# A change to a kernel

A Trainium2 kernel in Tile for eight cores. Each change is traced through the code before it is run; then its result is given, and at the end why.

## The inputs

From the reference program:

~~~python
D_MODEL = 2048
BATCH = 1
SEQ = 256
DEPTH = 1
GRID_W = 64
CTX_LEN = 256
F_WIDTH = D_MODEL // 2
F_GROUPS = 4
F_GW = F_WIDTH // F_GROUPS
M_HEADS = 8
M_WIDTH = D_MODEL // 2
M_DV = M_WIDTH // M_HEADS
M_DK = M_DV // 2
QK_WIDTH = 2 * M_HEADS * M_DK
N_GATES = 4 * M_HEADS
PROJ_WIDTH = F_WIDTH + QK_WIDTH + M_WIDTH + M_WIDTH + N_GATES
MIX_WIDTH = F_WIDTH + M_WIDTH
CHUNK = 64
CONV_K = 3
N_KEYS = 128
N_EXPERTS = N_KEYS * N_KEYS
PEER_HEADS = 8
PEER_TOPK = 16
PEER_QDIM = 256
PEER_BLOCK = 128
N_MOD = 6
EPS = 1e-6
kernel_name = 'hybrid_fnet_mlstm_peer_dit'
_drawn_inputs = setup_float32
def setup_float32(seed: int = 0) -> dict:
    key = jax.random.key(0)
    ks = jax.random.split(key, 20)
    nrm = lambda k, shape, s: jax.random.normal(k, shape, jnp.float32) * s
    L, D = DEPTH, D_MODEL
    f_bias = jnp.linspace(3.0, 6.0, M_HEADS, dtype=jnp.float32)
    i_bias = jnp.zeros((M_HEADS,), jnp.float32)
    gate_base = jnp.concatenate([i_bias, f_bias, i_bias, f_bias])
    return {
        'x': nrm(ks[0], (BATCH, SEQ, D), 1.0),
        'c': nrm(ks[1], (BATCH, D), 1.0),
        'ctx': nrm(ks[2], (BATCH, CTX_LEN, D), 1.0),
        'c_ctx': nrm(ks[3], (D,), 1.0),
        'w_mod': nrm(ks[4], (L, D, N_MOD * D), 0.5 * D ** -0.5),
        'b_mod': nrm(ks[5], (L, N_MOD * D), 0.02),
        'g_norm_mix': 1.0 + nrm(ks[6], (L, D), 0.02),
        'g_norm_ffn': 1.0 + nrm(ks[7], (L, D), 0.02),
        'w_in': nrm(ks[8], (L, D, PROJ_WIDTH), D ** -0.5),
        'b_gate': gate_base + nrm(ks[9], (L, N_GATES), 0.1),
        'conv_qk': nrm(ks[10], (L, CONV_K, CONV_K, QK_WIDTH), 1.0 / CONV_K),
        'g_fourier': 1.0 + nrm(ks[11], (L, F_WIDTH), 0.02),
        'g_mlstm': 1.0 + nrm(ks[12], (L, M_WIDTH), 0.02),
        'w_out': nrm(ks[13], (L, MIX_WIDTH, D), MIX_WIDTH ** -0.5),
        'w_query': nrm(ks[14], (L, D, PEER_HEADS * PEER_QDIM), D ** -0.5),
        'sub_keys': nrm(ks[15], (L, PEER_HEADS, 2, N_KEYS, PEER_QDIM // 2), (PEER_QDIM // 2) ** -0.5),
        'expert_u': nrm(ks[16], (L, N_EXPERTS, D), D ** -0.5),
        'expert_v': nrm(ks[17], (L, N_EXPERTS, D), 1.0),
        'g_final': 1.0 + nrm(ks[18], (D,), 0.02),
    }
def setup_float32(seed=0):
    import zlib
    import numpy as np
    out = dict(_drawn_inputs(seed))
    spreads = {}
    factors = {'g_norm_mix': 3.939,
     'g_fourier': 46.945,
     'g_mlstm': 74.277,
     'g_final': 23.292,
     'g_norm_ffn': 12.7}
    for name, (base, spread) in spreads.items():
        noise = np.random.default_rng([zlib.crc32(name.encode()), seed]).standard_normal(out[name].shape)
        drawn = base * np.exp(spread * noise) if base else spread * noise
        out[name] = __import__('jax').numpy.asarray(drawn.astype(out[name].dtype))
    for name, factor in factors.items():
        out[name] = (out[name] * factor).astype(out[name].dtype)
    return out
def setup_inputs():
    return {k: jnp.asarray(v).astype(jnp.bfloat16) for k, v in setup_float32(0).items()}
~~~

## The kernel

This version passes the check below. Parts that the changes do not touch are left out, as marked.

~~~python
import numpy as np
import concourse.bass as bass
import concourse.tile as tile
from concourse import mybir
F32 = mybir.dt.float32
BF = mybir.dt.bfloat16
U32 = mybir.dt.uint32
ALU = mybir.AluOpType
ACT = mybir.ActivationFunctionType
AX = mybir.AxisListType
N_CORES = 8
D = 2048
KT = 16
EPS = 1e-6
EXP_LN_SET = 6
GROUPS = [list(range(N_CORES))]
# ... lines 17 to 22 stand in the diff
        "w_query": (None, None, ALL),
        "sub_keys": (None, ALL, None, None, None),
        "g_norm_mix": (None, ALL),
        "g_norm_ffn": (None, ALL),
        "g_final": (ALL,),
        "g_mlstm": (None, ALL),
        "g_fourier": (None, ("core_a", "core_b")),
    }
def _constants():
# ... lines 32 to 46 left out
    for r in range(8):
        c0 = (r % 2) * 128
# ... lines 49 to 56 left out
def kernel(tc: tile.TileContext, ins: dict, outs: list) -> None:
# ... lines 58 to 60 left out
    bf_d = nc.inline_tensor(bfc, name="c_bf")
    tok_d = nc.inline_tensor(tokc, name="c_tok")
    sel_d = nc.inline_tensor(selc, name="c_sel")
    pid = nc.sync.partition_id()
    sync = nc.sync
    V, S, T, G = nc.vector, nc.scalar, nc.tensor, nc.gpsimd
    def load_tables():
        return S.add_instruction(
            mybir.InstLoadActFuncSet(
                name=nc.get_next_instruction_name(), engine=mybir.EngineType.Activation,
                ins=[], outs=[], act_func_set_id=EXP_LN_SET,
# ... lines 72 to 83 left out
    bulk, gate = [], []
    def load(out_, in_, depth=3):
        d = sync.dma_start(out=out_, in_=in_)
        after(d, *gate, bulk[-depth] if len(bulk) >= depth else None)
        bulk.append(d)
    def pe_order():
        return tc.manual_schedule(engines={mybir.EngineType.PE})
    def exchange(dst, src, **kw):
        with tc.collective(replica_groups=GROUPS, shared_outs=[dst], sems=1) as cc:
            inc = cc.remote_dma_broadcast_einops(dst, src, remote_sem=cc.sems[0], **kw)
            cc.wait_inc(cc.sems[0], inc, acquire=[dst])
    from contextlib import ExitStack
    with ExitStack() as top:
        AR = top.enter_context(tc.sbuf_pool(name="arena", bufs=1))
        P = top.enter_context(tc.sbuf_pool(name="persist", bufs=1))
        E = L = P
        U0, V0, W0 = 0, 65536, 131072
        def at(off, shape, dtype, name):
            return AR.tile(shape, dtype, name=name, tag=name, offset=off)
        M0 = V0 + 53 * 1024
# ... lines 104 to 106 left out
        def ps(shape, dtype=F32, tag="g"):
            return PS.tile(shape, dtype, name="psg", tag=tag)
        def pt():
            return PT.tile([128, 8, 128], BF, name="ptr", tag="tr")
        def pts(shape):
            return PT.tile(shape, F32, name="ptr", tag="tr")
        def pt32():
            return PT.tile([128, 256], F32, name="ptr", tag="tr")
        def pu(shape, dtype=F32):
            return PU.tile(shape, dtype, name="psu", tag="u")
        def warm(n):
            w_ = pu([128, 512])
            for _ in range(n):
                T.matmul(w_[:], cb[:, 0:128], cb[:, 0:512], start=True, stop=True)
        cf = P.tile([128, 7 * 128], F32, name="cf")
        cb = P.tile([128, 512], BF, name="cb")
        chant = P.tile([128, 1024], BF, name="chant")
        ctok = P.tile([128, 2, 256], BF, name="ctok")
        csel = P.tile([128, 8], F32, name="csel")
# ... lines 126 to 129 left out
        one1 = P.tile([128, 1], F32, name="one1")
        colp = P.tile([128, 18], F32, name="colp")
        modsb = P.tile([128, 6, 2, 2], F32, name="modsb")
        gz = P.tile([128, 2], F32, name="gz")
        wo = at(W0 + 28672, [128, KT, 256], BF, "wo")
        wq = at(W0 + 36864, [128, KT, 256], BF, "wq")
        uu = [at(U0 + 4096 * i, [128, D], BF, f"uu{i}") for i in range(KT)]
# ... lines 137 to 139 left out
        idf, tri, mask = cf[:, 0:128], [cf[:, 128:256], cf[:, 256:384]], None
        mwide = [cf[:, 384:640], cf[:, 640:896]]
        mdiag = [cf[:, 384:512], cf[:, 768:896]]
        idb, iota = cb[:, 0:128], cb[:, 128:256]
        chan = chant[:].rearrange("p (a b c) -> p a b c", a=2, b=2)
        wmod = ins["w_mod"][0].rearrange("(k p) n -> p k n", p=128)
        win = ins["w_in"][0].rearrange("(k p) n -> p k n", p=128)
        if True:
            xo = at(V0, [128, 4, 256], BF, "xo")
            rowc = E.tile([32, 128], BF, name="rowc")
            rowp = E.tile([18, 128], BF, name="rowp")
# ... lines 151 to 163 stand in the diff
            def wm_parts(seg):
                wm[seg] = at(W0 + WM[seg], [128, KT, 256], BF, f"wm{seg}")
                src = wmod[:, :, bass.ds(pid * 256 + seg * 2048, 256)]
# ... lines 167 to 181 stand in the diff
            G.dma_start(out=bg[:], in_=ins["b_gate"][0].partition_broadcast(128))
            gfb = at(W0 + 27904, [128, 256], BF, "gfb")
            G.dma_start(out=gfb[:], in_=ins["g_final"][:].partition_broadcast(128))
            G.dma_start(out=gml[:], in_=ins["g_mlstm"][0].partition_broadcast(128))
            wvgo = at(V0 + 32768, [128, KT, 288], BF, "wvgo")
            wqk = at(V0 + 41984, [128, KT, 128], BF, "wqk")
            load(wvgo[:, :, 128:160], win[:, :, 4096:4128], depth=3)
            load(wqk[:, :, 0:64], win[:, :, bass.ds(pid * 64 + 1024, 64)], depth=3)
            load(wqk[:, :, 64:128], win[:, :, bass.ds(pid * 64 + 1536, 64)], depth=3)
# ... lines 191 to 223 left out
            def mod_seg(seg):
                pm = pts([128, 2, 2])
                for m in range(2):
                    for k in range(KT):
                        last = T.matmul(
                            pm[:, m, :], wm[seg][:, k, m * 128 : (m + 1) * 128], csil[:, k, :],
                            start=(k == 0), stop=(k == KT - 1),
                        )
                V.tensor_tensor(
                    modsb[:, seg], pm[:], bmod[:, seg, :].unsqueeze(2).to_broadcast([128, 2, 2]), ALU.add
                )
                return last
# ... lines 236 to 242 stand in the diff
                ccol = E.tile([128, 32], F32, name="ccol")
                V.tensor_copy(ccol[:], tp[:, 0, 0:32])
                cexp = E.tile([128, 32], F32, name="cexp")
                S.activation(cexp[:], ccol[:], ACT.Exp, scale=-1.0)
                V.tensor_scalar_add(cexp[:], cexp[:], 1.0)
                V.reciprocal(cexp[:], cexp[:])
                csil = E.tile([128, KT, 2], BF, name="csil")
# ... lines 250 to 255 left out
                tp = pt()
# ... lines 257 to 260 left out
                tp = pt()
# ... lines 262 to 269 left out
                tp = pt()
# ... lines 271 to 273 left out
                gmix, gffn, gfou = colp[:, 12:14], colp[:, 14:16], colp[:, 16:18]
# ... lines 275 to 282 left out
                rs = E.tile([128, 4], F32, name="rs")
                V.tensor_reduce(ss[:], ssg[:].rearrange("p r j -> p j r"), AX.X, ALU.add)
                S.activation(rs[:], ss[:], ACT.Ln, scale=1.0 / D, bias=eps[:])
                S.activation(rs[:], rs[:], ACT.Exp, scale=-0.5)
                for j in range(4):
                    V.tensor_scalar_mul(xn[:, j, :], xo[:, j, :], rs[:, j : j + 1])
                tpm = [pu([128, 4, 128], BF) for m in range(2)]
                for m in range(2):
                    for j in range(4):
                        T.transpose(tpm[m][:, j, :], xn[:, j, m * 128 : (m + 1) * 128], idb)
# ... lines 293 to 299 stand in the diff
                        if v:
# ... lines 301 to 317 stand in the diff
            load(wf[:], win[:, :, bass.ds((pid >> 1) * 256, 256)], depth=5)
            load(chant[:], bf_d[:, 512:1536], depth=5)
            load(ctok[:], tok_d[bass.ds(pid, 1), :, :].rearrange("o p (a n) -> (o p) a n", a=2), depth=5)
            load(wvgo[:, :, 160:288], win[:, :, bass.ds(pid * 128 + 3072, 128)], depth=5)
            keyr = E.tile([128, 2, 128], BF, name="keyr")
            load(keyr[:], ins["sub_keys"][0, 0].rearrange("a n d -> n a d"))
            wo_s = ins["w_out"][0].rearrange("(k p) n -> p k n", p=128)
            wq_s = ins["w_query"][0].rearrange("(k p) n -> p k n", p=128)
            def load_u(*ii):
                for i in ii:
                    d = sync.dma_start_transpose(
                        out=uu[i][:].rearrange("p (k c) -> p k c", c=128), in_=ins["expert_u"][0, i * 128 : (i + 1) * 128, :]
# ... lines 330 to 344 stand in the diff
            so = at(M0 + 7808, [128, 2, 128], F32, "so")
            qkp = at(M0, [128, 6, 66], BF, "qkp")
            qkc = at(M0 + 832, [128, 258], BF, "qkc")
            V.memset(qkp[:], 0.0)
            V.memset(qkc[:], 0.0)
            pq = pu([128, 512])
# ... lines 351 to 366 stand in the diff
                    T.matmul(
                        pv[:], hTk(k, t * 128, (t + 1) * 128), wvgo[:, k, 0:128], start=(k == 0), stop=(k == KT - 1),
                    )
                S.copy(vx[:, t, 0:128], pv[:])
            u2 = at(M0 + 3712, [128, 2, 256], BF, "u2")
            pf = [pu([128, 256]) for J in range(2)]
            def fproj(J, ks):
                for k in ks:
                    T.matmul(
# ... lines 376 to 385 stand in the diff
                gsel = at(M0 + 7296, [128, 16, 8], F32, "gsel")
                V.tensor_tensor(
                    gsel[:], gall[:].rearrange("p t (g h) -> p (t g) h", h=8),
                    csel[:].unsqueeze(1).to_broadcast([128, 16, 8]), ALU.mult,
                )
                gt = E.tile([128, 16], F32, name="gt")
                V.tensor_reduce(gt[:], gsel[:], AX.X, ALU.add)
                g4 = gt[:].rearrange("p (t d s) -> p t d s", t=4, d=2)
                igate, fgate = g4[:, :, :, 0], g4[:, :, :, 1]
                lf = E.tile([128, 4, 2], F32, name="lf")
# ... lines 396 to 464 left out
                silu_s = S.activation(ee[:], ee[:], ACT.Exp, scale=-1.0)
# ... lines 466 to 472 left out
                flo = E.tile([128, 2, 2], F32, name="flo")
                V.tensor_tensor(flo[:], pmc[:], bcol[:, :, 2:4], ALU.add)
                S.activation(flo[:], flo[:], ACT.Exp, scale=-1.0)
                ex = at(V0, [128, 2, 4, 256], BF, "ex")
                for d in range(2):
                    for t in range(2):
                        S.activation(ex[:, d, t, :], cm[:, d, :], ACT.Exp, scale=-1.0, bias=acol[:, d, t : t + 1])
                    tw, td = (2, 3) if d == 0 else (3, 2)
                    o = (1 - d) * 128
# ... lines 482 to 488 stand in the diff
                    hp = slice(64 * (t // 2), 64 * (t // 2) + 64)
                    T.matmul(pS[:], qk_[hp, 1, (t % 2) * 128 : (t % 2) * 128 + 128], qk_[hp, 0, :], start=True, stop=True)
                    for d in range(2):
                        if t < 2 or (t == 2) == (d == 0):
                            sl = slice(0, 256)
                        else:
                            sl = slice((1 - d) * 128, (1 - d) * 128 + 128)
                        V.scalar_tensor_tensor(pw[:, d, t, sl], pS[:, sl], 0.125, ex[:, d, t, sl], ALU.mult, ALU.mult)
# ... lines 497 to 499 left out
                yb = E.tile([128, 2, 128], BF, name="yb")
                hh = at(M0 + 6272, [128, 2, 128], F32, "hh")
                h4 = at(V0 + 8192, [128, 2, 2, 128], F32, "h4")
                sm = E.tile([128, 2], F32, name="sm")
                rm = E.tile([128, 2], F32, name="rm")
                den = E.tile([128, 2, 2], F32, name="den")
                pn = ps([128, 2, 2, 128])
                pden = ps([128, 2, 2])
                for J in range(2):
                    for d in range(2):
                        tiles = [0, 1] + ([2] if J == 0 else [2, 3]) if d == 0 else [0, 1] + ([2, 3] if J == 0 else [3])
                        for i, t in enumerate(tiles):
                            w_ = pw[:, d, t, J * 128 : (J + 1) * 128]
# ... lines 513 to 538 stand in the diff
                V.tensor_tensor(h4[:], pn[:], den[:].unsqueeze(3).to_broadcast([128, 2, 2, 128]), ALU.mult)
                V.tensor_tensor(hh[:], h4[:, :, 0, :], h4[:, :, 1, :], ALU.add)
                jk = E.tile([128, 128], F32, name="jk")
                for J in range(2):
# ... lines 543 to 558 stand in the diff
                S.activation(sf[:], sf[:], ACT.Ln, scale=1.0 / 256, bias=eps[:])
# ... lines 560 to 598 stand in the diff
                zs = P.tile([128, 2, 260], BF, name="zs")
                sq = L.tile([128, 2, 256], BF, name="sq")
# ... lines 601 to 617 stand in the diff
                        x1T[:, m, :], px[m][:], modsb[:, 2, m, 0:1], xTown[:, m, :], ALU.mult, ALU.add
                    )
                    V.tensor_scalar_mul(zs[:, m, 0:256], x1T[:, m, :], gz[:, m : m + 1])
                    S.activation(sq[:, m, :], x1T[:, m, :], ACT.Square)
                pss = ps([128, 2])
# ... lines 623 to 629 left out
                zm = [at(W0 + 4160 * m, [128, 8, 260], BF, f"zm{m}") for m in range(2)]
                ss_all = L.tile([128, 8, 2], F32, name="ss_all")
                with tc.collective(replica_groups=GROUPS, shared_outs=[zm[0][:], zm[1][:], ss_all[:]], sems=3) as cc:
                    incs = [
                        cc.remote_dma_broadcast_einops(dst[:], src, remote_sem=cc.sems[i], repeat="R p f -> S p R f")
                        for i, (dst, src) in enumerate(((zm[0], zs[:, 0, :]), (zm[1], zs[:, 1, :]), (ss_all, ssl[:])))
# ... lines 636 to 656 stand in the diff
                for i in (14, 15):
                    load(uu[i][:], ins["expert_u"][0, i * 128 : (i + 1) * 128, :])
                pq = [ps([128, 257]) for a in range(2)]
                def qpart(m):
                    for a in range(2):
                        for r in range(8):
                            k = 2 * r + m
                            T.matmul(
                                pq[a][:], wq[:, k, a * 128 : (a + 1) * 128], zm[m][:, r, 0:257],
# ... lines 666 to 765 left out
            for J in range(2):
                pid_ = ps([16, 3, 128])
                for c in range(3):
                    T.transpose(pid_[:, c, :], pack[:, J, c, :], idf)
                V.tensor_copy(
                    idx[:, :, :, J * 16 : J * 16 + 16], pid_[:].rearrange("p c (s t) -> p s c t", s=8)
                )
            hk = L.tile([128, 96], F32, name="hk")
# ... lines 774 to 780 stand in the diff
                    r, h = n // 2, n % 2 * 8
# ... lines 782 to 787 stand in the diff
                pg = ps([128, 4, 128])
                o1 = at(W0 + 1024 * (t0 // 4 % 4), [128, 4, 128], BF, f"o1_{t0}")
                o2 = at(W0 + 4096 + 1024 * (t0 // 4 % 4), [128, 4, 128], BF, f"o2_{t0}")
                for t in range(t0, t0 + 4):
                    O = G if t % 4 == 3 else V
                    O.tensor_scalar(o1[:, t - t0, :], iota, hk3[:, 0, t : t + 1], hk3[:, 2, t : t + 1], ALU.is_equal, ALU.mult)
                    O.tensor_scalar(o2[:, t - t0, :], iota, hk3[:, 1, t : t + 1], None, ALU.is_equal)
                    T.matmul(pg[:, t - t0, :], o2[:, t - t0, :], o1[:, t - t0, :], start=True, stop=True)
                S.copy(
# ... lines 797 to 800 left out
            for h in range(2):
                after(G.memset(grecv[:, h, 0, 0, 0:1], 0.0), released)
            with tc.collective(replica_groups=GROUPS, shared_outs=[grecv[:, 0], grecv[:, 1]], sems=2) as cc:
                incs = [
                    cc.remote_dma_broadcast_einops(
                        grecv[:, h].rearrange("p r i t -> p r (i t)"), gsend[:, h].rearrange("p r i t -> p r (i t)"),
                        remote_sem=cc.sems[h], rearrange="R p S f -> S p R f",
                    )
                    for h in range(2)
                ]
# ... lines 811 to 823 stand in the diff
                if n == 8:
                    with tc.issue_after(mm.ins):
                        transpose_u(14, 15)
                pa = pu([128, 257])
                for m in range(2):
                    for r in range(8):
                        k = 2 * r + m
                        mm = T.matmul(
                            pa[:], uu[i][:, k * 128 : (k + 1) * 128], h2[:, m, r, 0:257],
                            start=(k == 0), stop=(k == KT - 1),
                        )
                S.copy(ubias[:, i : i + 1], pa[:, 256:257])
                last = S.activation(ag[:, i, :], pa[:, 0:256], ACT.Gelu_apprx_tanh, bias=ubias[:, i : i + 1])
            for h in range(2):
                for i in UO:
# ... lines 839 to 845 stand in the diff
            osend, orecv, frecv, fsend = [], [], [], []
            for c, (J, c0, w) in enumerate(chunks):
                osend.append(at(U0 + 4096 * c, [128, 8, w], BF, f"osend{c}"))
                orecv.append(at(U0 + 12288 + 4096 * c, [128, 8, w], BF, f"orecv{c}"))
                frecv.append(at(U0 + 24576 + 4224 * c, [128, 8, w + 2], BF, f"frecv{c}"))
                fsend.append(at(U0 + 37248 + 544 * c, [128, w + 2], BF, f"fsend{c}"))
            def partial(c, r):
                J, c0, w = chunks[c]
                po = pu([128, w])
                for n, i in enumerate(UO):
                    T.matmul(
                        po[:], ag[:, i, J * 128 : (J + 1) * 128], vv[r][:, i, c0 : c0 + w], start=(n == 0), stop=(n == KT - 1)
                    )
                if r % 2:
# ... lines 860 to 881 stand in the diff
                for c in cs:
                    w = chunks[c][2]
                    V.tensor_reduce(
                        st[:, 0:1], frecv[c][:].bitcast(F32)[:, :, w // 2 : w // 2 + 1].rearrange("p r o -> p o r"), AX.X, ALU.add
                    )
                    if c != cs[-1]:
                        V.tensor_scalar(st[:, 1:2], st[:, 0:1], 1.0 / D, EPS, ALU.mult, ALU.add)
                        base = st[:, 1:2]
                S.activation(st[:, 0:1], st[:, 0:1], ACT.Ln, scale=1.0 / D, bias=base)
                S.activation(st[:, 0:1], st[:, 0:1], ACT.Exp, scale=-0.5)
                for e, (r0, r1, q) in enumerate(((0, 6, sync), (6, 8, S))):
                    ob = at(U0 + 43776 + 4096 * J + 3072 * e, [128, r1 - r0, 256], BF, f"ob{J}{e}")
                    for c in cs:
                        _, c0, w = chunks[c]
                        src = frecv[c][:, r0:r1, 0:w]
                        if e:
                            S.activation(ob[:, :, c0 : c0 + w], src, ACT.Copy, scale=st[:, 0:1])
                        else:
                            V.tensor_scalar_mul(ob[:, :, c0 : c0 + w], src, st[:, 0:1])
                    q.dma_start(
# ... lines 902 to 931 stand in the diff
~~~

## The check

Each version is built for the chip and then run in the instruction-level simulator with its race detector on. The run must end, and the outputs must be finite and agree with the reference within bounds. A version can fail by a data race, a semaphore race, a deadlock, NaN or inf, wrong values, a read of memory that it has not written, or a refusal by the build. The simulator fills memory that was never written with NaN and refuses most reads of bytes that still belong to an earlier tile. Tile gives a tile its slot at its first write; tiles of one tag take their slots in the order in which the code first writes them, while other ready work may be reordered; a deadlock over slots is found when the kernel is built.

## Change 1, to the kernel above

~~~diff
--- before.py
+++ after.py
@@ -17,6 +17,8 @@
 ALL = ("core_a", "core_b", "hbm")
 def input_shard_spec():
     return {
+        "x": (None, None, ALL),
+        "ctx": (None, None, ALL),
         "expert_u": (None, ALL, None),
         "expert_v": (None, ALL, None),
         "w_out": (None, None, ALL),
@@ -151,13 +153,12 @@
             rowv = E.tile([9, 128], BF, name="rowv")
             bg = E.tile([128, 32], BF, name="bg")
             gml = E.tile([128, 128], BF, name="gml")
+            for j, n in enumerate(("ctx", "x")):
+                S.dma_start(out=xo[:, 2 * j : 2 * j + 2, :], in_=ins[n][0].rearrange("(j p) n -> p j n", p=128))
+            S.dma_start(out=cb[:], in_=bf_d[:, 0:512])
             S.dma_start(out=rowc[0:16, :], in_=ins["c"][0].rearrange("(k p) -> k p", p=128))
             S.dma_start(out=rowc[16:32, :], in_=ins["c_ctx"][:].rearrange("(k p) -> k p", p=128))
-            S.dma_start(out=cb[:], in_=bf_d[:, 0:512])
             own = bass.ds(pid * 256, 256)
-            sync.dma_start(out=xo[:, 0:2, :], in_=ins["ctx"][0].rearrange("(j p) n -> p j n", p=128)[:, :, own])
-            sync.dma_start(out=xo[:, 2:4, :], in_=ins["x"][0].rearrange("(j p) n -> p j n", p=128)[:, :, own])
-            sync.dma_start(out=csel[:], in_=sel_d[bass.ds(pid, 1), :, :].rearrange("o p h -> (o p) h"))
             conv = ins["conv_qk"][0].rearrange("a b n -> (a b) n")
             wm = [None] * 6
             WM = [8192, 0, 16384, 8192, 0, -8192]
@@ -167,15 +168,16 @@
                 return [(wm[seg][:, h : h + 8, :], src[:, h : h + 8, :]) for h in (0, 8)]
             first = wm_parts(1) + wm_parts(0)
             load(*first[0])
-            sync.dma_start(out=rowv[:, 0:64], in_=conv[:, bass.ds(pid * 64, 64)])
-            sync.dma_start(out=rowv[:, 64:128], in_=conv[:, bass.ds(pid * 64 + 512, 64)])
             sync.dma_start(
                 out=rowp[0:12, :],
                 in_=ins["b_mod"][0].rearrange("(s n) -> s n", s=6)[:, own].rearrange("s (m p) -> s m p", m=2),
             )
             load(*first[1])
-            load(*first[2], depth=4)
-            load(*first[3], depth=4)
+            sync.dma_start(out=rowv[:, 0:64], in_=conv[:, bass.ds(pid * 64, 64)])
+            sync.dma_start(out=rowv[:, 64:128], in_=conv[:, bass.ds(pid * 64 + 512, 64)])
+            load(*first[2], depth=5)
+            load(*first[3], depth=5)
+            sync.dma_start(out=csel[:], in_=sel_d[bass.ds(pid, 1), :, :].rearrange("o p h -> (o p) h"))
             G.dma_start(out=rowp[12:14, :], in_=ins["g_norm_mix"][0].rearrange("(m p) -> m p", p=128))
             G.dma_start(out=rowp[14:16, :], in_=ins["g_norm_ffn"][0].rearrange("(m p) -> m p", p=128))
             G.dma_start(out=rowp[16:18, :], in_=ins["g_fourier"][0].rearrange("(m p) -> m p", p=128))
@@ -236,7 +238,7 @@
             diag = at(V0 + 4096, [128, 9, 192], BF, "diag")
             xn = at(V0 + 2048, [128, 4, 256], BF, "xn")
             hs = at(V0 + 12288, [128, 2, 512], BF, "hs")
-            hTm = [at(V0 + 16384 + 8192 * m, [128, 8, 512], BF, f"hT{m}") for m in range(2)]
+            hTq = [[at(V0 + 16384 + 8192 * m + 4096 * q, [128, 8, 256], BF, f"hT{m}{q}") for q in range(2)] for m in range(2)]
             with pe_order():
                 tp = pt()
                 T.transpose(tp[:, 0, 0:32], rowc[:], cb[0:32, 0:32])
@@ -293,7 +295,7 @@
                 mod_first(0, (1,))
                 warm(10)
                 for m in range(2):
-                    for v in (0, 1):
+                    for v in (1, 0):
                         dst = hs[:, m, 256 - 256 * v : 512 - 256 * v]
                         src = tpm[m][:, 2 - 2 * v : 4 - 2 * v, :].rearrange("p j c -> p (j c)")
                         sc_, sh_ = pk[:, m, v : v + 1], modsb[:, 0, m, v : v + 1]
@@ -301,17 +303,21 @@
                             S.activation(dst, src, ACT.Identity, scale=sc_, bias=sh_)
                         else:
                             V.tensor_scalar(dst, src, sc_, sh_, ALU.mult, ALU.add)
-            with tc.collective(replica_groups=GROUPS, shared_outs=[hTm[0][:], hTm[1][:]], sems=2) as cc:
+            parts = [(m, q) for m in range(2) for q in range(2)]
+            with tc.collective(replica_groups=GROUPS, shared_outs=[hTq[m][q][:] for m, q in parts], sems=4) as cc:
                 incs = [
-                    cc.remote_dma_broadcast_einops(hTm[m][:], hs[:, m, :], remote_sem=cc.sems[m], repeat="R p f -> S p R f")
-                    for m in range(2)
+                    cc.remote_dma_broadcast_einops(
+                        hTq[m][q][:], hs[:, m, 256 * q : 256 * q + 256], remote_sem=cc.sems[i], repeat="R p f -> S p R f"
+                    )
+                    for i, (m, q) in enumerate(parts)
                 ]
-                for m in range(2):
-                    cc.wait_inc(cc.sems[m], incs[m], acquire=[hTm[m][:]])
+                for i, (m, q) in enumerate(parts):
+                    cc.wait_inc(cc.sems[i], incs[i], acquire=[hTq[m][q][:]])
             jnk = E.tile([1, 8], F32, name="jnk")
-            gate[:] = [G.tensor_copy(jnk[0:1, 0:1], hTm[0][0:1, 0, 0:1])]
+            gate[:] = [G.tensor_copy(jnk[0:1, 0:1], hTq[0][0][0:1, 0, 0:1])]
             def hTk(k, c0, c1):
-                return hTm[k % 2][:, k // 2, c0:c1]
+                q = c0 // 256
+                return hTq[k % 2][q][:, k // 2, c0 - 256 * q : c1 - 256 * q]
             KO = list(range(0, KT, 2)) + list(range(1, KT, 2))
             load(wvgo[:, :, 0:128], win[:, :, bass.ds(pid * 128 + 2048, 128)], depth=5)
             wf = at(V0 + 46080, [128, KT, 256], BF, "wf")
@@ -330,15 +336,21 @@
                     )
                     after(d, *gate, bulk[-3])
                     bulk.append(d)
+            for h in (0, 8):
+                load(wo[:, h : h + 8, :], wo_s[:, h : h + 8, :])
             for o_, i_ in wm_parts(2):
                 load(o_, i_)
             for o_, i_ in wm_parts(4) + wm_parts(3):
                 load(o_, i_)
             for h in (0, 8):
-                load(wo[:, h : h + 8, :], wo_s[:, h : h + 8, :])
-            for h in (0, 8):
                 load(wq[:, h : h + 8, :], wq_s[:, h : h + 8, :])
-            load_u(0)
+            def transpose_u(*ii):
+                for i in ii:
+                    for h in range(2):
+                        tp = pu([128, 8, 128], BF)
+                        for k in range(8):
+                            T.transpose(tp[:, k, :], uu[i][:, (h * 8 + k) * 128 : (h * 8 + k + 1) * 128], idb)
+                        S.copy(uu[i][:, h * 1024 : h * 1024 + 1024], tp[:].rearrange("p k c -> p (k c)"))
             vx = at(M0 + 8832, [128, 4, 130], BF, "vx")
             V.memset(vx[:, :, 128:129], 1.0)
             gall = at(M0 + 9888, [128, 4, 32], F32, "gall")
@@ -351,16 +363,19 @@
             pa = ps([33, 512])
             V.memset(pa[:], 0.0)
             pg4 = ps([128, 4, 32])
-            def gates(m):
+            def gates(m, q):
                 for k in KO[8 * m : 8 * m + 8]:
-                    for t in range(4):
+                    for t in (2 * q, 2 * q + 1):
                         T.matmul(
                             pg4[:, t, :], hTk(k, t * 128, (t + 1) * 128), wvgo[:, k, 128:160],
                             start=(k == KO[0] and t == 0), stop=(k == KO[-1] and t == 3),
                         )
-            def qkproj(m):
+            def qkproj(m, q):
                 for k in KO[8 * m : 8 * m + 8]:
-                    T.matmul(pq[:], wqk[:, k, :], hTk(k, 0, 512), start=(k == KO[0]), stop=(k == KO[-1]))
+                    T.matmul(
+                        pq[:, q * 256 : q * 256 + 256], wqk[:, k, :], hTk(k, q * 256, q * 256 + 256),
+                        start=(k == KO[0] and q == 0), stop=(k == KO[-1] and q == 1),
+                    )
             def vproj(t):
                 pv = pu([128, 128])
                 for k in range(KT):
@@ -376,10 +391,20 @@
                         pf[J][:], hTk(k, 256 + J * 128, 384 + J * 128), wf[:, k, :],
                         start=(k == 0), stop=(k == KT - 1),
                     )
+            def oproj(J):
+                po = pu([128, 128])
+                for k in range(KT):
+                    T.matmul(
+                        po[:], hTk(k, 256 + J * 128, 384 + J * 128), wvgo[:, k, 160:288],
+                        start=(k == 0), stop=(k == KT - 1),
+                    )
+                V.tensor_scalar_max(so[:, J, :], po[:], -40.0)
             with pe_order():
-                for m in range(2):
-                    gates(m)
-                    qkproj(m)
+                for m, q in parts[:3]:
+                    gates(m, q)
+                    qkproj(m, q)
+                gates(1, 1)
+                qkproj(1, 1)
                 V.tensor_tensor(gall[:], pg4[:], bg[:].unsqueeze(1).to_broadcast([128, 4, 32]), ALU.add)
                 S.copy(qkc[:, 1:257], pq[:, 0:256])
                 S.copy(qkp[:, 1:5, 1:65], pq[:, 256:512].rearrange("p (r c) -> p r c", r=4))
@@ -482,7 +507,8 @@
                     S.activation(ex[:, d, tw, :], lw[d][:], ACT.Exp, bias=acol[:, d, tw : tw + 1])
                     S.activation(ex[:, d, td, o : o + 128], ld[d][:], ACT.Exp, bias=acol[:, d, td : td + 1])
                 vproj(0)
-                fproj(0, range(KT))
+                oproj(0)
+                oproj(1)
                 pw = at(V0 + 4096, [128, 2, 4, 256], BF, "pw")
                 for t in range(4):
                     pS = ps([128, 256])
@@ -513,26 +539,10 @@
                             se = dict(start=(i == 0), stop=(i == len(tiles) - 1))
                             T.matmul(pn[:, J, d, :], w_, vx[:, t, 0:128], **se)
                             T.matmul(pden[:, J, d : d + 1], w_, vx[:, t, 128:129], **se)
-                fproj(1, range(KT))
-                for J in range(2):
-                    with tc.issue_after(silu_s.ins):
-                        S.copy(u2[:, J, :], pf[J][:])
-                def oproj(J):
-                    po = pu([128, 128])
-                    for k in range(KT):
-                        T.matmul(
-                            po[:], hTk(k, 256 + J * 128, 384 + J * 128), wvgo[:, k, 160:288],
-                            start=(k == 0), stop=(k == KT - 1),
-                        )
-                    V.tensor_scalar_max(so[:, J, :], po[:], -40.0)
-                oproj(0)
-                zf = at(M0 + 4736, [128, 2, 256], BF, "zf")
-                for a in range(2):
-                    pz = pu([128, 256])
-                    for J in range(2):
-                        T.matmul(pz[:], u2[:, J, a * 128 : (a + 1) * 128], ctok[:, J, :], start=(J == 0), stop=(J == 1))
-                    S.copy(zf[:, a, :], pz[:])
-                oproj(1)
+                S.activation(so[:], so[:], ACT.Exp, scale=-1.0)
+                S.activation(so[:], so[:], ACT.Ln, bias=one1[:])
+                S.activation(so[:], so[:], ACT.Exp, scale=-1.0)
+                V.tensor_tensor(so[:], so[:], gml[:].unsqueeze(1).to_broadcast([128, 2, 128]), ALU.mult)
                 V.scalar_tensor_tensor(den[:], pden[:], -1.0, flo[:].rearrange("p d j -> p j d"), ALU.mult, ALU.max)
                 V.tensor_tensor(den[:], den[:], pden[:], ALU.max)
                 V.reciprocal(den[:], den[:])
@@ -543,16 +553,31 @@
                     S.activation(jk[:], hh[:, J, :], ACT.Square, accum_out=sm[:, J : J + 1])
                 S.activation(rm[:], sm[:], ACT.Ln, scale=1.0 / 128, bias=eps[:])
                 S.activation(rm[:], rm[:], ACT.Exp, scale=-0.5)
+                for J in range(2):
+                    V.scalar_tensor_tensor(yb[:, J, :], hh[:, J, :], rm[:, J : J + 1], so[:, J, :], ALU.mult, ALU.mult)
+                fproj(0, range(KT))
+                S.copy(u2[:, 0, :], pf[0][:])
+                fproj(1, range(0, 12))
+                tp = pt()
+                for J in range(2):
+                    T.transpose(tp[:, J, :], yb[:, J, :], idb)
+                ymT = E.tile([128, 256], BF, name="ymT")
+                V.tensor_copy(ymT[:], tp[:, 0:2, :].rearrange("p a c -> p (a c)"))
+                zf = at(M0 + 4736, [128, 2, 256], BF, "zf")
+                pz = [pu([128, 256]) for a in range(2)]
+                for a in range(2):
+                    T.matmul(pz[a][:], u2[:, 0, a * 128 : (a + 1) * 128], ctok[:, 0, :], start=True, stop=False)
+                fproj(1, range(12, KT))
+                S.copy(u2[:, 1, 0:128], pf[1][:, 0:128])
+                V.tensor_copy(u2[:, 1, 128:256], pf[1][:, 128:256])
+                for a in range(2):
+                    T.matmul(pz[a][:], u2[:, 1, a * 128 : (a + 1) * 128], ctok[:, 1, :], start=False, stop=True)
+                S.copy(zf[:, 0, :], pz[0][:])
+                V.tensor_copy(zf[:, 1, :], pz[1][:])
                 py = pu([128, 256])
                 for i in range(4):
                     a, b = i // 2, i % 2
                     T.matmul(py[:], zf[:, a, b * 128 : (b + 1) * 128], chan[:, a, b, :], start=(i == 0), stop=(i == 3))
-                S.activation(so[:], so[:], ACT.Exp, scale=-1.0)
-                S.activation(so[:], so[:], ACT.Ln, bias=one1[:])
-                S.activation(so[:], so[:], ACT.Exp, scale=-1.0)
-                V.tensor_tensor(so[:], so[:], gml[:].unsqueeze(1).to_broadcast([128, 2, 128]), ALU.mult)
-                for J in range(2):
-                    V.scalar_tensor_tensor(yb[:, J, :], hh[:, J, :], rm[:, J : J + 1], so[:, J, :], ALU.mult, ALU.mult)
                 sf = E.tile([128, 1], F32, name="sf")
                 jf = at(M0 + 5760, [128, 256], BF, "jf")
                 S.activation(jf[:], py[:], ACT.Square, accum_out=sf[:])
@@ -560,39 +585,31 @@
                 S.activation(sf[:], sf[:], ACT.Exp, scale=-0.5)
                 yf = E.tile([128, 256], BF, name="yf")
                 V.tensor_scalar_mul(yf[:], py[:], sf[:])
+                mod_seg(2)
+                tp = pt()
+                for a in range(2):
+                    T.transpose(tp[:, a, :], yf[:, a * 128 : (a + 1) * 128], idb)
+                yfT = E.tile([128, 2, 128], BF, name="yfT")
+                for a in range(2):
+                    V.tensor_scalar_mul(yfT[:, a, :], tp[:, a, :], gfou[:, a : a + 1])
+                yf_all = at(V0 + 36864, [128, 8, 256], BF, "yf_all")
+                ym_all = at(V0 + 32768, [128, 8, 256], BF, "ym_all")
+                with tc.collective(replica_groups=GROUPS, shared_outs=[ym_all[:], yf_all[:]], sems=2) as cc:
+                    pairs = ((ym_all, ymT[:]), (yf_all, yfT[:].rearrange("p a c -> p (a c)")))
+                    incs = [
+                        cc.remote_dma_broadcast_einops(dst[:], src, remote_sem=cc.sems[i], repeat="R p f -> S p R f")
+                        for i, (dst, src) in enumerate(pairs)
+                    ]
+                    for i, (dst, _) in enumerate(pairs):
+                        cc.wait_inc(cc.sems[i], incs[i], acquire=[dst[:]])
+                mod_seg(4)
+                mod_seg(3)
                 tp = pt()
                 for a in range(2):
                     T.transpose(tp[:, a, :], keyr[:, a, :], idb)
                 V.tensor_copy(keyT[:], tp[:, 0:2, :])
-                mod_seg(2)
-                warm(3)
-                tp = pt()
-                for a in range(2):
-                    T.transpose(tp[:, a, :], yf[:, a * 128 : (a + 1) * 128], idb)
-                yfT = E.tile([128, 2, 128], BF, name="yfT")
-                for a in range(2):
-                    V.tensor_scalar_mul(yfT[:, a, :], tp[:, a, :], gfou[:, a : a + 1])
-                yf_all = at(V0 + 36864, [128, 8, 256], BF, "yf_all")
-                tp = pt()
-                for J in range(2):
-                    yt = T.transpose(tp[:, J, :], yb[:, J, :], idb)
-                ymT = E.tile([128, 256], BF, name="ymT")
-                V.tensor_copy(ymT[:], tp[:, 0:2, :].rearrange("p a c -> p (a c)"))
-                ym_all = at(V0 + 32768, [128, 8, 256], BF, "ym_all")
-                with tc.collective(replica_groups=GROUPS, shared_outs=[yf_all[:], ym_all[:]], sems=2) as cc:
-                    incs = [
-                        cc.remote_dma_broadcast_einops(dst[:], src, remote_sem=cc.sems[i], repeat="R p f -> S p R f")
-                        for i, (dst, src) in enumerate(((yf_all, yfT[:].rearrange("p a c -> p (a c)")), (ym_all, ymT[:])))
-                    ]
-                    for i, dst in enumerate((yf_all, ym_all)):
-                        cc.wait_inc(cc.sems[i], incs[i], acquire=[dst[:]])
-                mod_seg(4)
-                warm(2)
-                mod_seg(3)
-                warm(2)
-                gate[:] = [G.tensor_copy(jnk[0:1, 0:1], ym_all[0:1, 0, 0:1])]
-                for o_, i_ in wm_parts(5):
-                    load(o_, i_)
+                gate[:] = [G.tensor_copy(jnk[0:1, 0:1], yf_all[0:1, 0, 0:1])]
+                load(uu[0][:], ins["expert_u"][0, 0:128, :])
             with pe_order():
                 V.tensor_scalar_add(gz[:], modsb[:, 4, :, 0], 1.0)
                 V.tensor_tensor(gz[:], gz[:], gffn, ALU.mult)
@@ -601,17 +618,17 @@
                 yfv = yf_all[:].rearrange("p (g h) (a t) -> p g a h t", h=2, a=2)
                 px = [ps([128, 256]) for m in range(2)]
                 for m in range(2):
-                    for k in range(8):
+                    for k in range(8, KT):
                         T.matmul(
-                            px[m][:].rearrange("p (h t) -> p h t", h=2), wo[:, k, m * 128 : (m + 1) * 128],
-                            yfv[:, k // 2, k % 2], start=(k == 0), stop=False,
+                            px[m][:], wo[:, k, m * 128 : (m + 1) * 128], ym_all[:, k - 8, :], start=(k == 8), stop=False
                         )
                 V.tensor_copy(zs[:, :, 256:257], modsb[:, 3, :, 0:1])
                 V.memset(zs[:, :, 257:260], 0.0)
                 for m in range(2):
-                    for k in range(8, KT):
+                    for k in range(8):
                         T.matmul(
-                            px[m][:], wo[:, k, m * 128 : (m + 1) * 128], ym_all[:, k - 8, :], start=False, stop=(k == KT - 1)
+                            px[m][:].rearrange("p (h t) -> p h t", h=2), wo[:, k, m * 128 : (m + 1) * 128],
+                            yfv[:, k // 2, k % 2], start=False, stop=(k == 7),
                         )
                 for m in range(2):
                     V.scalar_tensor_tensor(
@@ -636,21 +653,13 @@
                     ]
                     for i, dst in enumerate((zm[0], zm[1], ss_all)):
                         cc.wait_inc(cc.sems[i], incs[i], acquire=[dst[:]])
-                mod_seg(5)
+                transpose_u(0)
                 x1t = at(W0 + 24832, [128, 2, 256], F32, "x1t")
                 pxt = ps([128, 2, 2, 128])
                 for J in range(2):
                     for m in range(2):
                         T.transpose(pxt[:, J, m, :], x1T[:, m, J * 128 : (J + 1) * 128], idf)
-                S.copy(x1t[:], pxt[:].rearrange("p j m c -> p j (m c)"))
-                ga2 = at(W0 + 26880, [128, 256], F32, "ga2")
-                pga = pt32()
-                for m in range(2):
-                    T.matmul(
-                        pga[:, m * 128 : (m + 1) * 128], modsb[:, 5, m, 0:1].to_broadcast([128, 128]), idf, start=True, stop=True
-                    )
-                S.copy(ga2[:], pga[:])
-                warm(3)
+                V.tensor_copy(x1t[:], pxt[:].rearrange("p j m c -> p j (m c)"))
                 gate[:] = [G.tensor_copy(jnk[0:1, 0:1], ss_all[0:1, 0, 0:1])]
                 load_u(*range(1, 9))
                 released = bulk[-1]
@@ -774,7 +783,7 @@
             after(G.memset(hk[:], 0.0), released)
             exchange(hk[:], idx[:].rearrange("p s c t -> p (s c t)"), rearrange="R p (S f) -> S (R p) f")
             gate[:] = [G.tensor_copy(jnk[0:1, 0:1], hk[0:1, 0:1])]
-            vv = [at(V0 + 8192 * r, [128, KT, 256], BF, f"vv{r}") for r in range(8)]
+            vv = [at(V0 + 8192 * r, [128, KT, 256], BF, f"vv{r}") for r in range(7)]
             vsrc = ins["expert_v"][0].rearrange("(i p) d -> p i d", p=128)
             def load_v(*parts, depth=3):
                 for n in parts:
@@ -782,6 +791,8 @@
                     load(vv[r][:, h : h + 8, :], vsrc[:, h : h + 8, r * 256 : (r + 1) * 256], depth=depth)
             load_u(*range(9, 14))
             released = bulk[-1]
+            for o_, i_ in wm_parts(5):
+                load(o_, i_)
             hk3 = hk[:].rearrange("p (c t) -> p c t", c=3)
             gsend = at(W0 + 28672, [128, 2, 8, 16, 16], BF, "gsend")
             for t0 in range(0, 32, 4):
@@ -811,13 +822,6 @@
                 for h in range(2):
                     cc.wait_inc(cc.sems[h], incs[h], acquire=[grecv[:, h]])
             UO = list(range(9)) + [14, 15] + list(range(9, 14))
-            def transpose_u(*ii):
-                for i in ii:
-                    for h in range(2):
-                        tp = pu([128, 8, 128], BF)
-                        for k in range(8):
-                            T.transpose(tp[:, k, :], uu[i][:, (h * 8 + k) * 128 : (h * 8 + k + 1) * 128], idb)
-                        S.copy(uu[i][:, h * 1024 : h * 1024 + 1024], tp[:].rearrange("p k c -> p (k c)"))
             ubias = L.tile([128, KT], F32, name="ubias")
             ag = at(W0 + 16640, [128, KT, 256], BF, "ag")
             for n, i in enumerate(UO):
@@ -839,7 +843,7 @@
                     av = ag[:, i, h * 128 : (h + 1) * 128].rearrange("p (r t) -> p r t", r=8)
                     V.tensor_tensor(av, av, grecv[:, h, :, i, :], ALU.mult)
             load_v(*range(4), depth=2)
-            load_v(*range(4, 16))
+            load_v(*range(4, 14))
             with tc.issue_after(last.ins):
                 load_tables()
             chunks = [(0, 0, 256), (1, 0, 192), (1, 192, 64)]
@@ -860,22 +864,37 @@
                     V.tensor_copy(osend[c][:, r, :], po[:])
                 else:
                     S.copy(osend[c][:, r, :], po[:])
-            def send(c):
-                exchange(orecv[c][:], osend[c][:], rearrange="R p S f -> S p R f")
+            def swap(sends, forwards):
+                jobs = [(frecv[c], fsend[c], True) for c in forwards] + [(orecv[c], osend[c], False) for c in sends]
+                with tc.collective(replica_groups=GROUPS, shared_outs=[j[0][:] for j in jobs], sems=len(jobs)) as cc:
+                    incs = []
+                    for n, (dst, src, gather) in enumerate(jobs):
+                        if gather:
+                            incs.append(cc.remote_dma_broadcast_einops(
+                                dst[:].bitcast(F32), src[:].bitcast(F32), remote_sem=cc.sems[n], repeat="R p f -> S p R f"
+                            ))
+                        else:
+                            incs.append(cc.remote_dma_broadcast_einops(
+                                dst[:], src[:], remote_sem=cc.sems[n], rearrange="R p S f -> S p R f"
+                            ))
+                    for n in reversed(range(len(jobs))):
+                        cc.wait_inc(cc.sems[n], incs[n], acquire=[jobs[n][0][:]])
             def finish(c):
                 J, c0, w = chunks[c]
-                psx = ps([128, w])
-                for r in range(8):
-                    T.matmul(psx[:], idb, orecv[c][:, r, :], start=(r == 0), stop=(r == 7))
                 x2 = at(U0 + 39168 + 1024 * c, [128, w], F32, f"x2_{c}")
-                V.tensor_tensor(x2[:], psx[:], ga2[:, c0 : c0 + w], ALU.mult)
+                if c < 2:
+                    V.tensor_reduce(x2[:], orecv[c][:].rearrange("p r w -> p w r"), AX.X, ALU.add)
+                    red = x2
+                else:
+                    red = ps([128, w])
+                    for r in range(8):
+                        T.matmul(red[:], idb, orecv[c][:, r, :], start=(r == 0), stop=(r == 7))
+                V.tensor_tensor(x2[:], red[:], ga2[:, c0 : c0 + w], ALU.mult)
                 V.tensor_tensor(x2[:], x2[:], x1t[:, J, c0 : c0 + w], ALU.add)
                 fs = fsend[c]
                 jk2 = at(U0 + 42240 + 512 * c, [128, w], BF, f"jk2_{c}")
                 S.activation(jk2[:], x2[:], ACT.Square, accum_out=fs[:, w : w + 2].bitcast(F32))
                 V.tensor_tensor(fs[:, 0:w], x2[:], gfb[:, c0 : c0 + w], ALU.mult)
-            def forward(c):
-                exchange(frecv[c][:].bitcast(F32), fsend[c][:].bitcast(F32), repeat="R p f -> S p R f")
             def store(J, cs):
                 st = L.tile([128, 2], F32, name=f"st{J}")
                 base = eps[:]
@@ -902,30 +921,33 @@
                         out=out[0, J * 128 : (J + 1) * 128, r0 * 256 : r1 * 256], in_=ob[:].rearrange("p r c -> p (r c)")
                     )
             with pe_order():
-                for r in range(3):
-                    partial(0, r)
+                partial(0, 0)
+                partial(0, 1)
+                mod_seg(5)
+                ga2 = at(W0 + 26880, [128, 256], F32, "ga2")
+                pga = pt32()
+                for m in range(2):
+                    T.matmul(
+                        pga[:, m * 128 : (m + 1) * 128], modsb[:, 5, m, 0:1].to_broadcast([128, 128]), idf, start=True, stop=True
+                    )
+                S.copy(ga2[:], pga[:])
+                vv.append(at(V0 + 57344, [128, KT, 256], BF, "vv7"))
+                load_v(14, 15)
+                partial(0, 2)
                 for r in range(3, 8):
                     partial(1, r - 3)
                     partial(0, r)
-                send(0)
+                swap((0,), ())
                 partial(1, 5)
                 partial(1, 6)
                 partial(1, 7)
-                send(1)
-                partial(2, 0)
                 finish(0)
-                partial(2, 1)
-                partial(2, 2)
-                forward(0)
-                partial(2, 3)
+                swap((1,), (0,))
+                for r in range(8):
+                    partial(2, r)
                 finish(1)
-                partial(2, 4)
-                partial(2, 5)
-                forward(1)
-                partial(2, 6)
-                partial(2, 7)
+                swap((2,), (1,))
                 store(0, (0,))
-                send(2)
                 finish(2)
-                forward(2)
+                swap((), (2,))
                 store(1, (1, 2))
~~~

### Trace

1. The diff, hunk by hunk.
- Spec: `x` and `ctx` become sharded on the last axis.
- Loads: `xo` and `cb` come on the Activation queue; `csel`, `rowv` and the depths move.
- `hTm` (2 tiles of 8192 bytes) becomes `hTq` (4 of 4096).
- `hs` is written with v=1 first. The collective has 4 semaphores.
- `wo` loads earlier. `load_u(0)` is replaced by a plain load plus `transpose_u(0)`.
- `gates` and `qkproj` are split by q, in one PSUM bank each.
- `oproj` and the `so` chain move up. `fproj`, `pz` and `u2` are rearranged (tag "u").
- The `ym` and `yf` exchange is reordered, and `px` accumulates `ym` first.
- `wm5`, `mod_seg(5)` and `ga2` move to the end, and `vv7` is delayed.
- `send`/`forward` become `swap`; `finish` reduces on VectorE for c<2.

2. Do the sharded shapes fit? 2048/8 = 256 columns, so `ins[n][0]` is [256, 256] and the rearrange gives [128, 2, 256]. j=0 writes `xo[:, 0:2]` (ctx) and j=1 writes `xo[:, 2:4]` (x), the same places as the removed DMAs. `own` stays defined before its use in `rowp`. It fits.

3. hTq. Tiles start at V0+16384, 20480, 24576 and 28672, each 8·256·2 = 4096 bytes, ending at V0+32768 where `wvgo` begins. For v=1, `dst` is columns 0:256 from `tpm[:, 0:2]` (ctx), which is q=0; v=0 gives q=1. In `hTk`, t=0 gives q=0, 0:128; t=3 gives c0=384, q=1, 128:256; `fproj` with J=1 gives the same. No printed call crosses 256, since `qkproj` now asks for 256 columns. Each of the four parts has its own semaphore and `acquire`, so no increment can stand in for another.

4. Could the split accumulation lose a partial sum? `pq` is [128, 512] F32, one whole bank. Call (0,0), k=0 carries `start`, clearing the bank's bits. Call (0,1), k=0 writes columns 256:512 without `start`; the Trainium skill's PSUM page says a matmul without the flag overwrites where the bit is clear. Later trips add. `stop` falls on k=15, q=1, in the last call (1,1). `pg4` likewise: `start` only at k=0, t=0; t=1, 2, 3 find clear bits; `stop` at k=15, t=3. All outputs span 128 partitions and columns are disjoint. Sums are complete.

5. Early `so`. `oproj(0)` and `oproj(1)` write both halves through VectorE before the three activations, and `yb` reads `so` after the `gml` product. `so` is M0+7808 to 8832; `gsel` ends at 7808 and `vx` starts at 8832. Lines 396–464 are left out and could place tiles too; nothing printed overlaps while `so` is live.

6. Slots of tag "u". First-write order among the rearranged tiles: `po`, `po`, `pf[0]`, `pf[1]`, `pz[0]`, `pz[1]`, `py`. `pf[0]` is freed by `S.copy(u2[:, 0, :], ...)`, which waits for nothing later on TensorE. While `fproj(1, range(0, 12))` is open, `pz[0]` and `pz[1]` are written, so three slots are live at once. With two slots this would deadlock, because `fproj(1, range(12, KT))` follows both in TensorE order. The count is in lines 104–106, left out. The printed lines do not establish fewer than three; this remains an open risk.

7. Is two engines reading `pf[1]` a bank collision? `S.copy(u2[:, 1, 0:128], ...)` and `V.tensor_copy(u2[:, 1, 128:256], ...)` read one bank. The skill's PSUM page says ScalarE and VectorE reads of one bank and quadrant collide. Both go through one tile, and Tile serializes any same-bank pair of two engines within a tensor, so they do not overlap. The two `pz` tiles have separate banks; each has `start=True` from J=0 and then adds J=1. `pf[1]` itself starts at k=0 and stops at k=15, undisturbed by the other banks.

8. The exchange. `ym_all` (V0+32768) and `yf_all` (V0+36864, to 40960) lie over `wvgo`, which ends at 41984. The last reads of `wvgo` are in `vproj` and `oproj`, all earlier in the code, so release precedes the shared outputs. `px`: `start=(k == 8)` on the first `ym` matmul, `stop=(k == 7)` on the last `yf` one, 16 products per m. The (h t) view covers the same 256 columns. `keyT` is still written before the later query code.

9. `uu[0]`. `load(uu[0][:], ...)` fills rows [128 experts, 2048]; `transpose_u(0)` transposes eight 128-column blocks per half into a BF tile and copies back over that half. Blocks k=0..7 are all read before the copy of half 0, and half 1 is separate bytes. The result has the layout the printed path already gives 14 and 15. `range(1, 9)`, 14, 15 and `range(9, 14)` cover the others; the first use is n=0, after the transpose.

10. `wm5`, at W0−8192 = V0+57344, runs 8192 bytes to W0. `vv[0..6]` end at V0+57344, so there is no overlap. `vv7` takes the same bytes and is loaded after `mod_seg(5)` reads them. `load_v(*range(4, 14))` reaches r=6; `load_v(14, 15)` gives r=7, after `vv.append`. The first `partial(·, 7)` is traced later.

11. Could `wm5` block itself? `mod_seg(5)` sits behind `partial(0, 1)`, which needs `ag`, hence `grecv`. If `grecv` overlapped `wm5` it would wait for `mod_seg(5)`: a cycle. Its offset is left out. Printed neighbours leave room elsewhere: `wq` at W0+36864 is exactly 8192 bytes and dead by then, while `zm` ends at W0+8320 and `ag` starts at 16640. No cycle is shown.

12. `ga2`: the `S.copy` precedes every `finish`, and W0+26880 to 27904 fits between `x1t` and `gfb`. `modsb[:, 5]` has no printed reader earlier.

13. `swap`. Trip 1: orecv[0] only, after `partial(0, 0..7)`. Trip 2: frecv[0] and orecv[1], after `finish(0)` and `partial(1, 0..7)`. Trip 3: frecv[1] and orecv[2]. Last: frecv[2]. All sends come before any wait, each with its own semaphore, and every core runs the same order, so the reversed waits cannot form a cycle. `store(0)` follows frecv[0]; `store(1)` follows frecv[1] and frecv[2].

14. `finish` for c<2: input [128, w, 8] BF, output `x2` F32, so accumulation is not low precision. The in-place multiply starts all operands at partition 0. For c=2, eight matmuls sum into `red`. Sizes 1024, 768 and 256 at steps of 1024 stay below `jk2` at U0+42240.

15. Weighing: no printed line gives a certain fault. The riskiest new access is the paired read of `pf[1]`, closed by Tile's per-tensor bank ordering; after it come the hidden slot count and the hidden place of `grecv`, either of which would show as a deadlock. The forecast is that the version passes.

Verdict before the run: it passes the check (chance of passing: 80 in 100).

### Result

The version passed the check.

## Why change 1 passed

A near version deadlocked:

~~~text
concourse.bass_interp.DeadlockException: Deadlock detected!
Tile vv7_1214 (needed by I-1753, InstDMACopy from kernel.py::88) is waiting for a slot of tag 'vv7' (without tag= or offset=, a tile's tag is its name) of pool 'arena' (bufs=1); live tiles on the bytes of that tag's free slots: wm5_1220.
If tiles on the same bytes must be live at the same time, give one of them other bytes, for example with offset= or a larger ring window.
Core 0, ins I-1987, InstMatmult from kernel.py::860 deadlocked waiting for instruction I-1753, InstDMACopy from kernel.py::88 to complete in instruction I-1987
[cut]
~~~

From that version to this one:

~~~diff
--- before.py
+++ after.py
@@ -784,5 +784,5 @@
             exchange(hk[:], idx[:].rearrange("p s c t -> p (s c t)"), rearrange="R p (S f) -> S (R p) f")
             gate[:] = [G.tensor_copy(jnk[0:1, 0:1], hk[0:1, 0:1])]
-            vv = [at(V0 + 8192 * r, [128, KT, 256], BF, f"vv{r}") for r in range(8)]
+            vv = [at(V0 + 8192 * r, [128, KT, 256], BF, f"vv{r}") for r in range(7)]
             vsrc = ins["expert_v"][0].rearrange("(i p) d -> p i d", p=128)
             def load_v(*parts, depth=3):
@@ -844,5 +844,5 @@
                     V.tensor_tensor(av, av, grecv[:, h, :, i, :], ALU.mult)
             load_v(*range(4), depth=2)
-            load_v(*range(4, 16))
+            load_v(*range(4, 14))
             with tc.issue_after(last.ins):
                 load_tables()
@@ -922,10 +922,6 @@
                     )
             with pe_order():
-                for r in range(3):
-                    partial(0, r)
-                for r in range(3, 8):
-                    partial(1, r - 3)
-                    partial(0, r)
-                swap((0,), ())
+                partial(0, 0)
+                partial(0, 1)
                 mod_seg(5)
                 ga2 = at(W0 + 26880, [128, 256], F32, "ga2")
@@ -936,4 +932,11 @@
                     )
                 S.copy(ga2[:], pga[:])
+                vv.append(at(V0 + 57344, [128, KT, 256], BF, "vv7"))
+                load_v(14, 15)
+                partial(0, 2)
+                for r in range(3, 8):
+                    partial(1, r - 3)
+                    partial(0, r)
+                swap((0,), ())
                 partial(1, 5)
                 partial(1, 6)
~~~

`wm5` and `vv7` both lie at V0+57344 and both take 16·256·2 = 8192 bytes, so they cannot be live together. The rule is in the message: a tile whose bytes belong to a live tile waits for their release. Tile releases `wm5` only after its last accessors, the matmuls of `mod_seg(5)`.

In the near version `load_v(*range(4, 16))` had to write `vv7` while `wm5` was live, so its DMA waited for the slot. Under `pe_order()` the loop up to `partial(0, 7)` came before `mod_seg(5)`. The message names both links: I-1753, a DMA, needs `vv7` while `wm5_1220` holds the bytes; I-1987, a matmul, waits for I-1753. I-1987 is likely the first read of `vv[7]` in `partial(0, 7)`. TensorE stalls there, so the `mod_seg(5)` matmuls behind it never release `wm5`.

This version reverses that. `mod_seg(5)` follows `partial(0, 0)` and `partial(0, 1)`, which of the `vv` tiles need only `vv[0]` and `vv[1]`. Only then do `vv.append(at(V0 + 57344, ...))` and `load_v(14, 15)` write `vv7`, and `partial(0, 7)` comes later still. The seven earlier tiles end at V0+7·8192 = V0+57344, so none of them touches `wm5`.

On a chip. No chip run of this version is shown, and a pass in the simulator leaves that open.

The trace in hindsight. The forecast was right. Step 10 decided it: it recounts the shared address and has `vv7` "loaded after `mod_seg(5)` reads them". It did not write out the cycle through TensorE order that the near version's message shows, and step 15 ranked the `pf[1]` read as riskier.



Step 13 reached the right end, with a simpler reason available: `cc.wait_inc` executes nothing by default, so the reversed order of waits holds no engine.

Steps 5, 6 and 11 rested on left-out lines. The result settles that tag "u" has slots enough for the three live tiles of step 6, that no slot cycle ran through `grecv`, and that nothing hidden over `so` failed the check.

To carry over. When a load is moved late onto bytes that a later tile shares, find the last reader of the first tile and the first reader of the second. If both run on an engine with a fixed order, the first tile's reader must come before the second's.
